# Chunk-wise sums of squares on the Scalar and Vector engines, and new pacing for the side work that prepares the layer-1 memory and token activations

A Trainium2 kernel in Tile, reviewed for correctness before it was run.

## The reference

~~~python
import numpy as np
import jax, jax.numpy as jnp
from jax import lax
D_MODEL = 2048
BATCH = 1
SEQ = 256
DEPTH = 2
CHUNK = 64
LEFT_CHUNKS = 8
BAND = (LEFT_CHUNKS + 1) * CHUNK
HEAD_DIM = 128
N_HEADS_TOTAL = D_MODEL // HEAD_DIM
N_HEADS_MEM = 4
N_HEADS_MAIN = N_HEADS_TOTAL - N_HEADS_MEM
W_MAIN = N_HEADS_MAIN * HEAD_DIM
W_MEM = N_HEADS_MEM * HEAD_DIM
N_MEM = 256
D_FF = 4 * D_MODEL
REL_CLIP = 256
Q_BLOCK = 128
N_A = DEPTH // 2
N_B = DEPTH - N_A
EPS = 1e-6
kernel_name = "yoco_chunked_relpos_stickbreaking_memory_block"
def rms_norm(x, g):
    xf = x.astype(jnp.float32)
    y = xf * lax.rsqrt(jnp.mean(xf * xf, axis=-1, keepdims=True) + EPS)
    return (y * g.astype(jnp.float32)).astype(x.dtype)
def split_heads(t, n_heads):
    return t.reshape(t.shape[:-1] + (n_heads, HEAD_DIM))
def rel_index():
    a = np.arange(CHUNK)[:, None, None]
    i = np.arange(LEFT_CHUNKS + 1)[None, :, None]
    b = np.arange(CHUNK)[None, None, :]
    dist = (LEFT_CHUNKS - i) * CHUNK + a - b
    return (np.clip(dist, -REL_CLIP, REL_CLIP) + REL_CLIP).reshape(CHUNK, BAND)
def chunk_band_attention(q, k, v, rel_table):
    B, S, H, Dh = q.shape
    nc = S // CHUNK
    pad = ((0, 0), (LEFT_CHUNKS, 0), (0, 0), (0, 0), (0, 0))
    qc = q.reshape(B, nc, CHUNK, H, Dh)
    kc = jnp.pad(k.reshape(B, nc, CHUNK, H, Dh), pad)
    vc = jnp.pad(v.reshape(B, nc, CHUNK, H, Dh), pad)
    scale = HEAD_DIM ** -0.5
    scores = jnp.concatenate(
        [jnp.einsum('bnqhd,bnkhd->bhnqk', qc, kc[:, i:i + nc]) for i in range(LEFT_CHUNKS + 1)],
        axis=-1).astype(jnp.float32) * scale
    bias = jnp.transpose(rel_table[jnp.asarray(rel_index())], (2, 0, 1)).astype(jnp.float32)
    chunk_id = np.arange(nc)[:, None]
    offset = np.repeat(np.arange(LEFT_CHUNKS + 1), CHUNK)[None, :]
    valid = jnp.asarray(chunk_id - LEFT_CHUNKS + offset >= 0)
    scores = jnp.where(valid[None, None, :, None, :], scores + bias[None, :, None], -jnp.inf)
    p = jax.nn.softmax(scores, axis=-1).astype(v.dtype)
    p = p.reshape(B, H, nc, CHUNK, LEFT_CHUNKS + 1, CHUNK)
    out = jnp.einsum('bhnqk,bnkhd->bnqhd', p[..., 0, :], vc[:, 0:nc])
    for i in range(1, LEFT_CHUNKS + 1):
        out = out + jnp.einsum('bhnqk,bnkhd->bnqhd', p[..., i, :], vc[:, i:i + nc])
    return out.reshape(B, S, H * Dh)
def stick_breaking_attention(q, k, v):
    B, S, H, Dh = q.shape
    scale = HEAD_DIM ** -0.5
    outs = []
    for s0 in range(0, S, Q_BLOCK):
        s1 = s0 + Q_BLOCK
        z = jnp.einsum('bqhd,bkhd->bhqk', q[:, s0:s1], k[:, :s1]).astype(jnp.float32) * scale
        t_idx = s0 + jnp.arange(Q_BLOCK)[:, None]
        s_idx = jnp.arange(s1)[None, :]
        causal = s_idx < t_idx
        sp = jnp.where(causal, jax.nn.softplus(z), 0.0)
        stick = lax.cumsum(sp, axis=3, reverse=True) - sp
        a = jnp.where(causal, jnp.exp(jax.nn.log_sigmoid(z) - stick), 0.0).astype(v.dtype)
        outs.append(jnp.einsum('bhqk,bkhd->bqhd', a, v[:, :s1]))
    return jnp.concatenate(outs, axis=1).reshape(B, S, H * Dh)
def memory_attention(qm, mem_n, w_kv, g_q, g_k):
    B, S = qm.shape[0], qm.shape[1]
    kv = mem_n @ w_kv
    km = rms_norm(split_heads(kv[..., :W_MEM], N_HEADS_MEM), g_k)
    vm = split_heads(kv[..., W_MEM:], N_HEADS_MEM)
    qm = rms_norm(qm, g_q)
    s = jnp.einsum('bqhd,bkhd->bhqk', qm, km).astype(jnp.float32) * (HEAD_DIM ** -0.5)
    p = jax.nn.softmax(s, axis=-1).astype(vm.dtype)
    return jnp.einsum('bhqk,bkhd->bqhd', p, vm).reshape(B, S, W_MEM)
def sq_relu_mlp(h, g, w_in, w_out):
    return jnp.square(jax.nn.relu(rms_norm(h, g) @ w_in)) @ w_out
def setup_inputs(seed: int = 0) -> dict:
    key = jax.random.key(seed)
    ks = jax.random.split(key, 16)
    f32 = jnp.float32
    nrm = lambda k, shape, s: jax.random.normal(k, shape, f32) * s
    gain = lambda k, shape: 1.0 + 0.05 * jax.random.normal(k, shape, f32)
    return {
        "x": nrm(ks[0], (BATCH, SEQ, D_MODEL), 1.0),
        "mem": nrm(ks[1], (BATCH, N_MEM, D_MODEL), 1.0),
        "norm_attn": gain(ks[2], (DEPTH, D_MODEL)),
        "norm_mem": gain(ks[3], (DEPTH, D_MODEL)),
        "norm_mlp": gain(ks[4], (DEPTH, D_MODEL)),
        "w_in_a": nrm(ks[5], (N_A, D_MODEL, 3 * W_MAIN + W_MEM), D_MODEL ** -0.5),
        "qk_gain_a": gain(ks[6], (N_A, 2, HEAD_DIM)),
        "rel_bias": nrm(ks[7], (N_A, 2 * REL_CLIP + 1, N_HEADS_MAIN), 0.1),
        "norm_kv": gain(ks[8], (D_MODEL,)),
        "w_kv_shared": nrm(ks[9], (D_MODEL, 2 * W_MAIN), D_MODEL ** -0.5),
        "w_q_b": nrm(ks[10], (N_B, D_MODEL, W_MAIN + W_MEM), D_MODEL ** -0.5),
        "w_mem_kv": nrm(ks[11], (DEPTH, D_MODEL, 2 * W_MEM), D_MODEL ** -0.5),
        "qk_gain_mem": gain(ks[12], (DEPTH, 2, HEAD_DIM)),
        "w_o": nrm(ks[13], (DEPTH, D_MODEL, D_MODEL), D_MODEL ** -0.5),
        "w_mlp_in": nrm(ks[14], (DEPTH, D_MODEL, D_FF), D_MODEL ** -0.5),
        "w_mlp_out": nrm(ks[15], (DEPTH, D_FF, D_MODEL), D_FF ** -0.5),
    }
def reference(x, mem, norm_attn, norm_mem, norm_mlp, w_in_a, qk_gain_a, rel_bias,
              norm_kv, w_kv_shared, w_q_b, w_mem_kv, qk_gain_mem, w_o, w_mlp_in, w_mlp_out):
    h = x
    k_sb = None
    v_sb = None
    for layer in range(DEPTH):
        xn = rms_norm(h, norm_attn[layer])
        mem_n = rms_norm(mem, norm_mem[layer])
        if layer < N_A:
            proj = xn @ w_in_a[layer]
            q = rms_norm(split_heads(proj[..., :W_MAIN], N_HEADS_MAIN), qk_gain_a[layer, 0])
            k = rms_norm(split_heads(proj[..., W_MAIN:2 * W_MAIN], N_HEADS_MAIN), qk_gain_a[layer, 1])
            v = split_heads(proj[..., 2 * W_MAIN:3 * W_MAIN], N_HEADS_MAIN)
            y_main = chunk_band_attention(q, k, v, rel_bias[layer])
            qm = proj[..., 3 * W_MAIN:]
        else:
            if layer == N_A:
                kv = rms_norm(h, norm_kv) @ w_kv_shared
                k_sb = split_heads(kv[..., :W_MAIN], N_HEADS_MAIN)
                v_sb = split_heads(kv[..., W_MAIN:], N_HEADS_MAIN)
            proj = xn @ w_q_b[layer - N_A]
            q = split_heads(proj[..., :W_MAIN], N_HEADS_MAIN)
            y_main = stick_breaking_attention(q, k_sb, v_sb)
            qm = proj[..., W_MAIN:]
        y_mem = memory_attention(split_heads(qm, N_HEADS_MEM), mem_n, w_mem_kv[layer],
                                 qk_gain_mem[layer, 0], qk_gain_mem[layer, 1])
        h = h + jnp.concatenate([y_main, y_mem], axis=-1) @ w_o[layer]
        h = h + sq_relu_mlp(h, norm_mlp[layer], w_mlp_in[layer], w_mlp_out[layer])
    return h
_drawn_inputs = setup_inputs
def setup_inputs(seed=0):
    import zlib
    import numpy as np
    out = dict(_drawn_inputs(seed))
    spreads = {}
    factors = {'norm_attn': 3.75,
     'norm_mem': 8.0,
     'qk_gain_a': 5.636,
     'rel_bias': 4.152,
     'norm_kv': 2.882,
     'qk_gain_mem': 8.0}
    for name, (base, spread) in spreads.items():
        noise = np.random.default_rng([zlib.crc32(name.encode()), seed]).standard_normal(out[name].shape)
        drawn = base * np.exp(spread * noise) if base else spread * noise
        out[name] = __import__('jax').numpy.asarray(drawn.astype(out[name].dtype))
    for name, factor in factors.items():
        out[name] = (out[name] * factor).astype(out[name].dtype)
    return out
~~~

## The kernel before

This version passed the check below.

~~~python
from collections import deque
from contextlib import ExitStack
import concourse.bass as bass
import concourse.tile as tile
from concourse import mybir
from concourse.masks import make_identity
from concourse._compat import with_exitstack
F32 = mybir.dt.float32
F32R = mybir.dt.float32r
AF = mybir.ActivationFunctionType
ALU = mybir.AluOpType
AX = mybir.AxisListType
PSUM = bass.MemoryType.PSUM
P = 128
D = 2048
T = 256
KT = D // P
NH = 12
NM = 4
HD = 128
FF = 8192
NCH = FF // D
EPS = 1e-6
QSCALE = HD ** -0.5
MASKED = -3.0e38
REL = 513
G_ATTN0, G_ATTN1, G_MEM0, G_MEM1, G_MLP0, G_MLP1, G_KV = (16 * i for i in range(7))
G_QK = 7 * 16
N_SMALL = G_QK + 6
WO_ORDER = [12, 13, 14, 15] + list(range(12))
AHEAD = 3
FIRST = 4
FIRST_UP = 2
WARM_UP = 4
class InOrder:
    def __init__(self, tc, engine):
        self._tc, self._engine = tc, engine
    def __getattr__(self, name):
        fn = getattr(self._engine, name)
        def call(*args, **kwargs):
            return self._tc.keep_in_program_order(fn(*args, **kwargs))
        return call
class Engines:
    def __init__(self, tc):
        nc = tc.nc
        self.tensor = InOrder(tc, nc.tensor)
        self.vector, self.scalar, self.gpsimd, self.sync = nc.vector, nc.scalar, nc.gpsimd, nc.sync
@with_exitstack
def trunk(
    ctx: ExitStack,
    tc: tile.TileContext,
    x_t: bass.AP,
    mem_t: bass.AP,
    small: bass.AP,
    rel: bass.AP,
    w_in: bass.AP,
    w_mem: bass.AP,
    w_kv_v: bass.AP,
    w_kv_k: bass.AP,
    w_q: bass.AP,
    w_qm: bass.AP,
    w_o: bass.AP,
    w_up: bass.AP,
    w_down: bass.AP,
    out: bass.AP,
):
    nc = Engines(tc)
    const = ctx.enter_context(tc.tile_pool(name="const", bufs=1))
    raws = ctx.enter_context(tc.tile_pool(name="raws", bufs=5))
    his = ctx.enter_context(tc.tile_pool(name="his", bufs=4))
    los = ctx.enter_context(tc.tile_pool(name="los", bufs=4))
    acts = ctx.enter_context(tc.tile_pool(name="acts", bufs=2))
    grp = ctx.enter_context(tc.tile_pool(name="grp", bufs=13))
    wide = ctx.enter_context(tc.tile_pool(name="wide", bufs=6))
    nar = ctx.enter_context(tc.tile_pool(name="nar", bufs=6))
    tiny = ctx.enter_context(tc.tile_pool(name="tiny", bufs=4))
    ps_mm = ctx.enter_context(tc.tile_pool(name="ps_mm", bufs=4, space=PSUM))
    ps_s = ctx.enter_context(tc.tile_pool(name="ps_s", bufs=2, space=PSUM))
    ps_t = ctx.enter_context(tc.tile_pool(name="ps_t", bufs=1, space=PSUM))
    ps_y = ctx.enter_context(tc.tile_pool(name="ps_y", bufs=1, space=PSUM))
    nc.scalar.preload_act_table_set("natural_log_exp_and_others")
    zeros = wide.tile([P, 512], F32, name="zeros", tag="wide")
    nc.vector.memset(zeros[:], 0.0)
    cold = ps_s.tile([P, 512], F32, name="cold", tag="s")
    for _ in range(WARM_UP):
        nc.tensor.matmul(cold[:, :T], zeros[:, :P], zeros[:, :T], start=True, stop=True)
    sm = const.tile([P, N_SMALL], F32, name="sm")
    ident = const.tile([P, P], F32, name="ident")
    make_identity(tc.nc, ident[:])
    ones = const.tile([P, P], F32, name="ones")
    nc.gpsimd.memset(ones[:], 1.0)
    neg_ones = const.tile([P, P], F32, name="neg_ones")
    nc.gpsimd.memset(neg_ones[:], -1.0)
    neg_tri = const.tile([P, P], F32, name="neg_tri")
    nc.gpsimd.affine_select(
        out=neg_tri[:], in_=neg_ones[:], pattern=[[-1, P]], compare_op=ALU.is_ge,
        fill=0.0, base=0, channel_multiplier=1,
    )
    neg_tri_r = const.tile([P, P], F32R, name="neg_tri_r")
    nc.scalar.copy(neg_tri_r[:], neg_tri[:])
    neg_half = const.tile([P, 4], F32, name="neg_half")
    nc.gpsimd.memset(neg_half[:], -0.5)
    stream = []
    prepared = deque()
    state = {"next": 0}
    def prepare():
        i = state["next"]
        if i >= len(stream):
            return
        state["next"] = i + 1
        raw = raws.tile([P, 1024], F32, name=f"raw{i}", tag="raw")
        hi = his.tile([P, 1024], F32R, name=f"hi{i}", tag="hi")
        lo = los.tile([P, 1024], F32R, name=f"lo{i}", tag="lo")
        step = 512 if i < 3 else 1024
        for c in range(0, 1024, step):
            nc.sync.dma_start(raw[:, c : c + step], stream[i][:, c : c + step])
            if i == 0 and c == 0:
                first_tokens()
        for c in range(0, 1024, step):
            part = slice(c, c + step)
            nc.scalar.copy(hi[:, part], raw[:, part])
            nc.vector.tensor_tensor(
                lo[:, part], raw[:, part], hi[:, part].bitcast(F32), op=ALU.subtract
            )
        prepared.append((hi, lo))
    def weights():
        while len(prepared) < AHEAD + 1 and state["next"] < len(stream):
            prepare()
        return prepared.popleft()
    waiting = deque()
    active = []
    clock = {"slot": 0, "last": -99}
    def start_side(g):
        active.append(g)
    def queue_side(g, gap):
        waiting.append((g, gap, clock["slot"] + 5))
    def slot():
        clock["slot"] += 1
        if waiting and clock["slot"] >= max(clock["last"] + waiting[0][1], waiting[0][2]):
            active.append(waiting.popleft()[0])
            clock["last"] = clock["slot"]
        for g in list(active):
            try:
                next(g)
            except StopIteration:
                active.remove(g)
    def finish_side():
        while waiting or active:
            slot()
    def mm(o, lhs, rhs, start, stop):
        nc.tensor.matmul(o, lhs, rhs, start=start, stop=stop)
    def tokens_major(act, evacuate):
        banks = [ps_mm.tile([P, 512], F32, name="acc", tag="acc") for _ in range(2)]
        for half in range(8):
            hi, lo = weights()
            for k2 in range(2):
                kt = 2 * half + k2
                h512 = hi[:, k2 * 512 : (k2 + 1) * 512]
                l512 = lo[:, k2 * 512 : (k2 + 1) * 512]
                for m in range(2):
                    a_hi = act[:, kt, m * P : (m + 1) * P]
                    a_lo = act[:, kt, T + m * P : T + (m + 1) * P]
                    mm(banks[m][:], a_hi, h512, kt == 0, False)
                    mm(banks[m][:], a_hi, l512, False, False)
                    mm(banks[m][:], a_lo, h512, False, kt == KT - 1)
            if half == 7:
                evacuate(banks)
            slot()
    def half_unit(bank, act, order, first, last):
        hi, lo = weights()
        def wide_ones():
            for k8 in range(8):
                w = slice(k8 * P, (k8 + 1) * P)
                mm(
                    bank[:], hi[:, w], act[:, order[k8], :],
                    first and k8 == 0, last and k8 == 7,
                )
        def narrow_ones():
            for k8 in range(8):
                w = slice(k8 * P, (k8 + 1) * P)
                mm(bank[:, T:], lo[:, w], act[:, order[k8], :T], False, False)
        if first:
            wide_ones()
            narrow_ones()
        else:
            narrow_ones()
            wide_ones()
    def one_bank(act, evacuate):
        bank = ps_mm.tile([P, 512], F32, name="acc", tag="acc")
        for half in range(2):
            hi, lo = weights()
            for k8 in range(8):
                kt = 8 * half + k8
                w = slice(k8 * P, (k8 + 1) * P)
                mm(bank[:, :T], hi[:, w], act[:, kt, :T], kt == 0, False)
                mm(bank[:, :T], hi[:, w], act[:, kt, T:], False, False)
                mm(bank[:, :T], lo[:, w], act[:, kt, :T], False, kt == KT - 1)
            if half == 0:
                slot()
        evacuate(bank)
        slot()
    def features_major(act, evacuate, order=tuple(range(KT))):
        bank = ps_mm.tile([P, 512], F32, name="acc", tag="acc")
        half_unit(bank, act, order[:8], True, False)
        slot()
        half_unit(bank, act, order[8:], False, True)
        evacuate(bank)
        slot()
    def halves_first(act, n, evacuate, order=tuple(range(KT)), between=None):
        banks = []
        for _ in range(n):
            bank = ps_mm.tile([P, 512], F32, name="acc", tag="acc")
            half_unit(bank, act, order[:8], True, False)
            banks.append(bank)
            slot()
        if between is not None:
            between()
        for i in range(n):
            half_unit(banks[i], act, order[8:], False, True)
            evacuate(i, banks[i])
            slot()
    def low_part(bank):
        low = nar.tile([P, T], F32, name="low", tag="nar")
        nc.scalar.copy(low[:], bank[:, T:])
        return low
    def pin(ins, pinned=True):
        if pinned:
            tc.keep_in_program_order(ins)
    def split_scaled(dst, kt, src, gain, pinned=False):
        g = sm[:, gain + kt : gain + kt + 1]
        pin(nc.scalar.activation(dst[:, kt, :T], src, AF.Copy, scale=g), pinned)
        pin(
            nc.vector.scalar_tensor_tensor(
                out=dst[:, kt, T:], in0=src, scalar=g, in1=dst[:, kt, :T].bitcast(F32),
                op0=ALU.mult, op1=ALU.subtract,
            ),
            pinned,
        )
    def split_psum(dst, kt, src):
        nc.scalar.copy(dst[:, kt, :T], src)
        nc.vector.tensor_tensor(
            dst[:, kt, T:], src, dst[:, kt, :T].bitcast(F32), op=ALU.subtract
        )
    def add_square(acc, src, first, pinned=False):
        if first:
            pin(nc.gpsimd.tensor_tensor(acc[:], src, src, op=ALU.mult), pinned)
        else:
            sq = nar.tile([P, T], F32, name="sq", tag="nar")
            pin(nc.gpsimd.tensor_tensor(sq[:], src, src, op=ALU.mult), pinned)
            nc.gpsimd.tensor_tensor(acc[:], acc[:], sq[:], op=ALU.add)
    def square_sum(name):
        return const.tile([P, T], F32, name=name, tag="sqsum", bufs=2)
    def token_stats(acc, name):
        ps = ps_y.tile([P, 512], F32, name="stat", tag="y")
        for m in range(2):
            mm(ps[:, 2 * m : 2 * m + 2], acc[:, m * P : (m + 1) * P], ones[:, 0:2], True, True)
        ms = const.tile([P, 4], F32, name=f"ms_{name}")
        nc.vector.tensor_scalar(
            ms[:], ps[:, 0:4], 1.0 / D, EPS, op0=ALU.mult, op1=ALU.add
        )
        r = const.tile([P, 4], F32, name=f"r_{name}")
        nc.gpsimd.tensor_tensor(r[:], ms[:], neg_half[:], op=ALU.pow)
        eps_ms = const.tile([P, 4], F32, name=f"em_{name}")
        nc.vector.tensor_scalar_mul(eps_ms[:], ms[:], EPS)
        return r, eps_ms
    def spread(r, scale, name):
        ps = ps_y.tile([P, 512], F32, name="spread", tag="y")
        for m in range(2):
            dg = nar.tile([P, P], F32, name="dg", tag="nar")
            nc.vector.tensor_scalar_mul(dg[:], ident[:], r[:, 2 * m : 2 * m + 1])
            mm(ps[:, m * P : (m + 1) * P], ones[:], dg[:], True, True)
        rb = const.tile([P, T], F32, name=f"rb_{name}")
        nc.vector.tensor_copy(rb[:], ps[:, :T])
        rbs = const.tile([P, T], F32, name=f"rbs_{name}")
        nc.vector.tensor_scalar_mul(rbs[:], rb[:], scale)
        return rb, rbs
    def inverse_square(acc, name):
        ps = ps_y.tile([P, 512], F32, name="inv", tag="y")
        mm(ps[:, :T], ones[:], acc[:], True, True)
        r2 = const.tile([P, T], F32, name=f"r2_{name}", tag="r2")
        nc.vector.tensor_scalar(r2[:], ps[:, :T], 1.0 / D, EPS, op0=ALU.mult, op1=ALU.add)
        nc.vector.reciprocal(r2[:], r2[:])
        return r2
    def normed_heads(banks, eps_ms, gain, dst):
        def half(m):
            sq = wide.tile([P, 512], F32, name="sqw", tag="wide")
            nc.scalar.activation(sq[:], banks[m][:], AF.Square)
            ss = tiny.tile([P, 4], F32, name="ss", tag="ss")
            nc.vector.tensor_reduce(
                ss[:], sq[:].rearrange("p (h d) -> p h d", d=HD), AX.X, ALU.add
            )
            ms = tiny.tile([P, 4], F32, name="msq", tag="msq")
            nc.vector.tensor_scalar(
                ms[:], ss[:], 1.0 / HD, eps_ms[:, 2 * m : 2 * m + 1], op0=ALU.mult, op1=ALU.add
            )
            s = tiny.tile([P, 4], F32, name="sroot", tag="sroot")
            nc.gpsimd.tensor_tensor(s[:], ms[:], neg_half[:], op=ALU.pow)
            qn = wide.tile([P, 512], F32, name="qn", tag="wide")
            nc.vector.tensor_tensor(
                qn[:].rearrange("p (h d) -> p h d", d=HD),
                banks[m][:].rearrange("p (h d) -> p h d", d=HD),
                s[:].unsqueeze(2).to_broadcast([P, 4, HD]),
                op=ALU.mult,
            )
            return qn
        def side():
            qns = [half(0), half(1)]
            yield
            yield
            for m in range(2):
                yield
                tp = ps_t.tile([P, 512], F32, name="tp", tag="t")
                for j in range(4):
                    nc.tensor.transpose(
                        tp[:, j * P : (j + 1) * P], qns[m][:, j * P : (j + 1) * P], ident[:]
                    )
                nc.scalar.activation(
                    dst.rearrange("p (h t) -> p h t", t=T)[:, :, m * P : (m + 1) * P],
                    tp[:].rearrange("p (h t) -> p h t", t=P),
                    AF.Copy,
                    scale=gain,
                )
        g = side()
        next(g)
        start_side(g)
    def value_heads(banks, r, dst):
        for m in range(2):
            nc.scalar.activation(
                dst[:, m * 512 : (m + 1) * 512], banks[m][:], AF.Copy,
                scale=r[:, 2 * m : 2 * m + 1],
            )
    def heads4(name):
        return grp.tile([P, 1024], F32, name=name, tag="g4")
    def soft_tail(p, spans, rs, vt, j, y, head, ready=None, lag=1):
        for m, (lo, hi) in enumerate(spans):
            nc.vector.tensor_scalar_mul(p[:, lo:hi], p[:, lo:hi], rs[:, m : m + 1])
        n = spans[-1][1]
        tp = None
        blocks = []
        for m, (lo, hi) in enumerate(spans):
            for k in range((hi - lo) // P):
                blocks.append((k, m, lo + k * P))
        blocks.sort()
        for _ in range(lag):
            yield
        tp = ps_t.tile([P, 512], F32, name="tp", tag="t")
        for i, (k, m, c) in enumerate(blocks):
            nc.tensor.transpose(tp[:, i * P : (i + 1) * P], p[:, c : c + P], ident[:])
        pt = wide.tile([P, 512], F32, name="pt", tag="wide")
        nc.scalar.copy(pt[:, :n], tp[:, :n])
        for _ in range(lag):
            yield
        while ready is not None and clock["slot"] < ready.get("v", clock["slot"] + 1) + j:
            yield
        yp = ps_y.tile([P, 512], F32, name="yp", tag="y")
        n0 = sum(1 for b in blocks if b[0] == 0) * P
        v0 = vt[:, j * HD : (j + 1) * HD]
        v1 = vt[:, 512 + j * HD : 512 + (j + 1) * HD]
        mm(yp[:, :T], v0, pt[:, :n0], True, False)
        mm(yp[:, T - (n - n0) : T], v1, pt[:, n0:n], False, True)
        split_psum(y, head, yp[:, :T])
    def mem_head(qm, km, vm, j, y, lag):
        s = ps_s.tile([P, 512], F32, name="s", tag="s")
        k = km[:, j * T : (j + 1) * T]
        for m in range(2):
            q = qm[:, j * T + m * P : j * T + (m + 1) * P]
            mm(s[:, m * T : (m + 1) * T], q, k, True, True)
        nmax = tiny.tile([P, 2], F32, name="nmax", tag="nmax")
        nc.vector.tensor_reduce(
            nmax[:], s[:].rearrange("p (m k) -> p m k", k=T), AX.X, ALU.max, negate=True
        )
        p = wide.tile([P, 512], F32, name="p", tag="wide")
        sums = tiny.tile([P, 2], F32, name="sums", tag="sums")
        for m in range(2):
            nc.scalar.activation(
                p[:, m * T : (m + 1) * T], s[:, m * T : (m + 1) * T], AF.Exp,
                bias=nmax[:, m : m + 1], accum_out=sums[:, m : m + 1],
            )
        rs = tiny.tile([P, 2], F32, name="rs", tag="rs")
        nc.vector.reciprocal(rs[:], sums[:])
        for _ in range(lag):
            yield
        yield from soft_tail(p, [(0, T), (T, 2 * T)], rs, vm, j, y, NH + j, None, lag)
    def band_head(qt, kt_, vt, j, head, y, ready, lag):
        bias = nar.tile([P, T], F32, name="bias", tag="bias", bufs=4)
        nc.sync.dma_start(
            bias[:],
            bass.AP(tensor=rel.tensor, offset=rel.offset + head * REL + 129, ap=[[1, P], [1, T]]),
        )
        nc.gpsimd.memset(bias[0:64, 0:64], MASKED)
        yield
        s = ps_s.tile([P, 512], F32, name="s", tag="s")
        q0 = qt[:, j * T : j * T + P]
        q1 = qt[:, j * T + P : (j + 1) * T]
        mm(s[:, 0:P], q0, kt_[:, j * T : j * T + P], True, True)
        mm(s[:, P : P + T], q1, kt_[:, j * T : (j + 1) * T], True, True)
        ns = wide.tile([P, 512], F32, name="ns", tag="wide")
        nmax = tiny.tile([P, 2], F32, name="nmax", tag="nmax")
        for m, (lo, hi) in enumerate([(0, P), (P, P + T)]):
            n = hi - lo
            nc.vector.tensor_tensor_reduce(
                out=ns[:, lo:hi], in0=s[:, lo:hi], in1=bias[:, n - 1 :: -1] if n < T else bias[:, ::-1],
                scale=-1.0, scalar=-MASKED, op0=ALU.add, op1=ALU.min,
                accum_out=nmax[:, m : m + 1],
            )
        p = ns
        sums = tiny.tile([P, 2], F32, name="sums", tag="sums")
        for m, (lo, hi) in enumerate([(0, P), (P, P + T)]):
            nc.scalar.activation(
                p[:, lo:hi], ns[:, lo:hi], AF.Exp, bias=nmax[:, m : m + 1], scale=-1.0,
                accum_out=sums[:, m : m + 1],
            )
        rs = tiny.tile([P, 2], F32, name="rs", tag="rs")
        nc.vector.reciprocal(rs[:], sums[:])
        for _ in range(lag):
            yield
        yield from soft_tail(p, [(0, P), (P, P + T)], rs, vt, j, y, head, ready, lag)
    def strict(t):
        v = t.rearrange("p (b t) -> p b t", t=P)[:, 0:3:2, :]
        nc.gpsimd.affine_select(
            out=v, in_=v, pattern=[[0, 2], [1, P]], compare_op=ALU.is_gt, fill=0.0, base=0,
            channel_multiplier=-1,
        )
    def stick_head(q, kt_, vt, j, head, y, lags):
        N = T + P
        z = ps_s.tile([P, 512], F32, name="z", tag="s")
        def zmm(o, lhs, rhs, start, stop):
            nc.tensor.matmul(o, lhs, rhs, start=start, stop=stop, skip_group_check=True)
        k0 = kt_[:, j * T : j * T + P]
        k1 = kt_[:, j * T + P : (j + 1) * T]
        zmm(z[:, :T], k0, q[:], True, False)
        zmm(z[:, T:N], k1, q[:, P:], False, True)
        e = wide.tile([P, 512], F32, name="e", tag="wide")
        nc.scalar.activation(e[:, :N], z[:, :N], AF.Abs)
        nc.scalar.activation(e[:, :N], e[:, :N], AF.Exp, scale=-1.0)
        nc.scalar.activation(e[:, :N], e[:, :N], AF.Ln, bias=1.0)
        sp = wide.tile([P, 512], F32, name="sp", tag="wide")
        nc.vector.scalar_tensor_tensor(
            out=sp[:, :N], in0=z[:, :N], scalar=0.0, in1=e[:, :N], op0=ALU.max, op1=ALU.add
        )
        strict(sp[:, :N])
        sp_hi = wide.tile([P, 512], F32R, name="sp_hi", tag="wide_r", bufs=2)
        nc.scalar.copy(sp_hi[:, :N], sp[:, :N])
        sp_lo = wide.tile([P, 512], F32R, name="sp_lo", tag="wide_r", bufs=2)
        nc.vector.tensor_tensor(
            sp_lo[:, :N], sp[:, :N], sp_hi[:, :N].bitcast(F32), op=ALU.subtract
        )
        for _ in range(lags[0]):
            yield
        zmm(z[:, :N], neg_tri_r[:], sp_hi[:, :N], False, False)
        zmm(z[:, :N], neg_tri_r[:], sp_lo[:, :N], False, False)
        zmm(z[:, P:T], neg_ones[:], sp[:, T:N], False, True)
        a = wide.tile([P, 512], F32, name="a", tag="wide")
        nc.scalar.activation(a[:, :N], z[:, :N], AF.Exp)
        strict(a[:, :N])
        for _ in range(lags[1]):
            yield
        yp = ps_y.tile([P, 512], F32, name="yp", tag="y")
        mm(yp[:, :T], vt[:, j * HD : (j + 1) * HD], a[:, :T], True, False)
        mm(yp[:, P:T], vt[:, 512 + j * HD : 512 + (j + 1) * HD], a[:, T:N], False, True)
        split_psum(y, head, yp[:, :T])
    def new_act(name):
        return acts.tile([P, KT, 2 * T], F32R, name=name, tag="act")
    def load_tokens(src, name, queue):
        chunks = []
        for c in range(4):
            t = heads4(f"{name}{c}")
            pin(queue.dma_start(t[:], src[c]))
            chunks.append(t)
        return lambda kt: chunks[kt // 4][:, (kt % 4) * T : (kt % 4 + 1) * T]
    def wide_group(w):
        stream.extend(w[h] for h in range(8))
    for l in range(2):
        for g in range(2):
            wide_group(w_mem[l, g])
    wide_group(w_in[9])
    for i in range(3):
        for part in (0, 1, 2):
            wide_group(w_in[3 * part + i])
    def wo_stream(l):
        first = range(FIRST)
        for h in range(2):
            for o in first:
                stream.append(w_o[l, o, h])
        for o in range(FIRST, KT):
            for h in range(2):
                stream.append(w_o[l, o, h])
    def mlp_stream(l):
        for c in range(NCH):
            n = FIRST_UP if c == 0 else 0
            for h in range(2):
                for f in range(n):
                    stream.append(w_up[l, c * KT + f, h])
            for f in range(n, KT):
                for h in range(2):
                    stream.append(w_up[l, c * KT + f, h])
            for o in range(KT):
                for h in range(2):
                    stream.append(w_down[l, o, 2 * c + h])
    wo_stream(0)
    mlp_stream(0)
    for g in range(3):
        wide_group(w_kv_v[g])
    for h in range(NH):
        for u in range(2):
            stream.append(w_kv_k[h, u])
    wide_group(w_qm[0])
    for h in range(NH):
        for u in range(2):
            stream.append(w_q[h, u])
    wo_stream(1)
    mlp_stream(1)
    def spaced(fn, n, per, start=0):
        for i in range(start, n, per):
            for k in range(i, min(i + per, n)):
                fn(k)
            yield
    def delayed(g, n):
        for _ in range(n):
            yield
        yield from g
    def later(fn, n):
        def side():
            for _ in range(n):
                yield
            fn()
            yield
        start_side(side())
    mem_c = [heads4(f"memc{c}") for c in range(4)]
    def mem(kt):
        return mem_c[kt // 4][:, (kt % 4) * T : (kt % 4 + 1) * T]
    mg0 = new_act("mg0")
    mem_sq = square_sum("mem_sq")
    def mem_split(kt):
        split_scaled(mg0, kt, mem(kt), G_MEM0)
    def first_tokens():
        nc.sync.dma_start(sm[:], small)
        nc.sync.dma_start(mem_c[0][:, :512], mem_t[0, :, :512])
    prepare()
    nc.sync.dma_start(mem_c[0][:, 512:], mem_t[0, :, 512:])
    for kt in range(4):
        mem_split(kt)
    prepare()
    nc.sync.dma_start(mem_c[1][:], mem_t[1])
    prepare()
    mem_split(4)
    mem_split(5)
    prepare()
    nc.sync.dma_start(mem_c[2][:], mem_t[2])
    def mem_load():
        nc.sync.dma_start(mem_c[3][:], mem_t[3])
    later(mem_load, 1)
    start_side(spaced(mem_split, KT, 2, start=6))
    start_side(spaced(lambda kt: add_square(mem_sq, mem(kt), kt == 0), KT, 2))
    mg1 = new_act("mg1")
    start_side(delayed(spaced(lambda kt: split_scaled(mg1, kt, mem(kt), G_MEM1, True), KT, 2), 6))
    mstat = {}
    xg = None
    xs = None
    def mem_stat_side():
        mstat["r"], mstat["em"] = token_stats(mem_sq, "mem")
        yield
    start_side(delayed(mem_stat_side(), 11))
    km, vm = [], []
    for l, mg in enumerate((mg0, mg1)):
        if l == 1:
            xg = new_act("xg")
            start_side(spaced(lambda kt: split_scaled(xg, kt, xs(kt), G_ATTN0, True), KT, 2))
        k_, v_ = heads4(f"km{l}"), heads4(f"vm{l}")
        g = G_QK + 2 * (1 + l) + 1
        tokens_major(
            mg,
            lambda b, k_=k_, g=g: later(
                lambda: normed_heads(b, mstat["em"], sm[:, g : g + 1], k_[:]), 6 if l == 0 else 0
            ),
        )
        if l == 0:
            xs = load_tokens(x_t, "xc", nc.sync)
            x_sq = square_sum("x_sq")
            start_side(delayed(spaced(lambda kt: add_square(x_sq, xs(kt), kt == 0, True), KT, 1), 6))
        tokens_major(mg, lambda b, v_=v_: value_heads(b, mstat["r"], v_))
        km.append(k_)
        vm.append(v_)
    gq = const.tile([P, 3], F32, name="gq")
    for i in range(3):
        nc.vector.tensor_scalar_mul(
            gq[:, i : i + 1], sm[:, G_QK + 2 * i : G_QK + 2 * i + 1], QSCALE
        )
    def out_proj(l, y, resid, done):
        def evac(o, bank):
            low = low_part(bank)
            r = resid(o)
            low2 = nar.tile([P, T], F32, name="low2", tag="nar")
            nc.gpsimd.tensor_tensor(low2[:], low[:], r, op=ALU.add)
            nc.vector.tensor_tensor(r, bank[:, :T], low2[:], op=ALU.add)
            done(o)
        halves_first(y, FIRST, evac, WO_ORDER, finish_side)
        for o in range(FIRST, KT):
            features_major(y, lambda b, o=o: evac(o, b), WO_ORDER)
    def mlp(l, xg_, sq, h, done):
        inv = {}
        def inverse():
            inv["r2"] = inverse_square(sq, f"mlp{l}")
        later(inverse, 4)
        for c in range(NCH):
            hid = new_act(f"hid{l}_{c}")
            def up(f, bank):
                low = low_part(bank)
                t = nar.tile([P, T], F32, name="up", tag="nar")
                nc.vector.tensor_tensor(t[:], bank[:, :T], low[:], op=ALU.add)
                a = nar.tile([P, T], F32, name="upsq", tag="nar")
                nc.vector.scalar_tensor_tensor(
                    out=a[:], in0=t[:], scalar=0.0, in1=t[:], op0=ALU.max, op1=ALU.mult
                )
                nc.scalar.copy(hid[:, f, :T], a[:])
                nc.gpsimd.tensor_tensor(
                    hid[:, f, T:], a[:], hid[:, f, :T].bitcast(F32), op=ALU.subtract
                )
            n = FIRST_UP if c == 0 else 0
            halves_first(xg_, n, up)
            for f in range(n, KT):
                features_major(xg_, lambda b, f=f: up(f, b))
            def down(o, bank):
                low = low_part(bank)
                t = nar.tile([P, T], F32, name="dn", tag="nar")
                nc.vector.tensor_tensor(t[:], bank[:, :T], low[:], op=ALU.add)
                nc.gpsimd.tensor_tensor(t[:], t[:], inv["r2"][:], op=ALU.mult)
                nc.gpsimd.tensor_tensor(h(o), h(o), t[:], op=ALU.add)
                if c == NCH - 1:
                    done(o)
            def down_last(o, bank):
                t = nar.tile([P, T], F32, name="dn", tag="nar")
                nc.vector.tensor_tensor(t[:], bank[:, :T], inv["r2"][:], op=ALU.mult)
                nc.vector.tensor_tensor(h(o), h(o), t[:], op=ALU.add)
                done(o)
            for o in range(KT):
                if l == 1 and c == NCH - 1 and o == KT - 1:
                    one_bank(hid, lambda b, o=o: down_last(o, b))
                else:
                    features_major(hid, lambda b, o=o: down(o, b))
    def x_stat_side():
        yield
        mstat["xr"], mstat["xem"] = token_stats(x_sq, "x")
    start_side(x_stat_side())
    qm = heads4("qm0")
    tokens_major(xg, lambda b: normed_heads(b, mstat["xem"], gq[:, 1:2], qm[:]))
    y = new_act("y0")
    for j in range(NM):
        queue_side(mem_head(qm, km[0], vm[0], j, y, 2), 4)
    for i in range(3):
        q_, k_, v_ = heads4(f"q{i}"), heads4(f"k{i}"), heads4(f"v{i}")
        tokens_major(xg, lambda b: normed_heads(b, mstat["xem"], gq[:, 0:1], q_[:]))
        tokens_major(
            xg, lambda b: normed_heads(b, mstat["xem"], sm[:, G_QK + 1 : G_QK + 2], k_[:])
        )
        ready = {}
        for j in range(4):
            queue_side(band_head(q_, k_, v_, j, 4 * i + j, y, ready, 1), 2 if i < 2 else 1)
        def values(b, v_=v_, ready=ready):
            value_heads(b, mstat["xr"], v_)
            ready["v"] = clock["slot"] + 2
        tokens_major(xg, values)
    def stored(src, name):
        return load_tokens(src, name, nc.scalar)
    h = stored(x_t, "h")
    mg = {}
    def after_attn(l, gain):
        mg["xg"] = new_act(f"mlpx{l}")
        mg["sq"] = square_sum(f"mlpsq{l}")
        def done(o):
            split_scaled(mg["xg"], o, h(o), gain)
            add_square(mg["sq"], h(o), o == 0)
        return done
    out_proj(0, y, h, after_attn(0, G_MLP0))
    kvx = {}
    def to_b(o):
        if o == 0:
            kvx["xg"] = new_act("kvx")
            kvx["sq"] = square_sum("kvsq")
        split_scaled(kvx["xg"], o, h(o), G_KV)
        add_square(kvx["sq"], h(o), o == 0)
    mlp(0, mg["xg"], mg["sq"], h, to_b)
    qx = new_act("qx")
    start_side(spaced(lambda kt: split_scaled(qx, kt, h(kt), G_ATTN1, True), KT, 1))
    bst = {}
    def b_stat_side():
        yield
        yield
        yield
        bst["r"], bst["em"] = token_stats(kvx["sq"], "b")
        yield
        yield
        bst["rb"], bst["rbs"] = spread(bst["r"], QSCALE, "b")
    start_side(b_stat_side())
    vb, kb = [], []
    for g in range(3):
        v_ = heads4(f"vb{g}")
        tokens_major(kvx["xg"], lambda b: value_heads(b, bst["r"], v_))
        vb.append(v_)
    def scaled(bank, dst, rb):
        low = low_part(bank)
        t = nar.tile([P, T], F32, name="sc", tag="nar")
        nc.vector.tensor_tensor(t[:], bank[:, :T], low[:], op=ALU.add)
        nc.gpsimd.tensor_tensor(dst, t[:], rb[:], op=ALU.mult)
    for g in range(3):
        kb.append(heads4(f"kb{g}"))
    for hd in range(NH):
        dst = kb[hd // 4][:, (hd % 4) * T : (hd % 4 + 1) * T]
        features_major(kvx["xg"], lambda b: scaled(b, dst, bst["rb"]))
    qm = heads4("qm1")
    tokens_major(qx, lambda b: normed_heads(b, bst["em"], gq[:, 2:3], qm[:]))
    y = new_act("y1")
    for hd in range(NH):
        q = nar.tile([P, T], F32, name=f"qb{hd}", tag="qb", bufs=3)
        features_major(qx, lambda b: scaled(b, q[:], bst["rbs"]))
        wait, *lags = (1, 2, 2) if hd < NH - 2 else (0, 2, 2) if hd < NH - 1 else (0, 2, 1)
        start_side(delayed(stick_head(q, kb[hd // 4], vb[hd // 4], hd % 4, hd, y, lags), wait))
        if hd in (1, 3, 5, 7):
            j = hd // 2
            start_side(mem_head(qm, km[1], vm[1], j, y, 2))
    out_proj(1, y, h, after_attn(1, G_MLP1))
    def store(o):
        nc.sync.dma_start(out[o], h(o))
    mlp(1, mg["xg"], mg["sq"], h, store)
def _columns(v):
    return v.reshape(KT, P).T
def _wide(w):
    k, n = w.shape
    return w.reshape(8, 2, P, n // 512, 512).transpose(3, 0, 2, 1, 4).reshape(n // 512, 8, P, 1024)
def _narrow(w, order=None):
    k, n = w.shape
    t = w.reshape(k // P, P, n // P, P)
    if order is not None:
        t = t[order]
    return t.reshape(k // 1024, 8, P, n // P, P).transpose(3, 0, 2, 1, 4).reshape(n // P, k // 1024, P, 1024)
def _tokens(x):
    return x.T.reshape(4, 4, P, T).transpose(0, 2, 1, 3).reshape(4, P, 1024)
def kernel(**inputs):
    import numpy as np
    import concourse.bacc as bacc
    from concourse.bass_utils import run_bass_kernel_spmd
    a = {k: np.asarray(v) for k, v in inputs.items()}
    W = NH * HD
    small = np.concatenate(
        [_columns(a["norm_attn"][0]), _columns(a["norm_attn"][1])]
        + [_columns(a["norm_mem"][0]), _columns(a["norm_mem"][1])]
        + [_columns(a["norm_mlp"][0]), _columns(a["norm_mlp"][1]), _columns(a["norm_kv"])]
        + [a["qk_gain_a"][0].T, a["qk_gain_mem"][0].T, a["qk_gain_mem"][1].T],
        axis=1,
    )
    kv = a["w_kv_shared"]
    given = {
        "x_t": _tokens(a["x"][0]),
        "mem_t": _tokens(a["mem"][0]),
        "small": small,
        "rel": a["rel_bias"][0].T,
        "w_in": _wide(a["w_in_a"][0]),
        "w_mem": np.stack([_wide(w) for w in a["w_mem_kv"]]),
        "w_kv_v": _wide(kv[:, W:]),
        "w_kv_k": _narrow(kv[:, :W]),
        "w_q": _narrow(a["w_q_b"][0][:, :W]),
        "w_qm": _wide(a["w_q_b"][0][:, W:]),
        "w_o": np.stack([_narrow(w, WO_ORDER) for w in a["w_o"]]),
        "w_up": np.stack([_narrow(w) for w in a["w_mlp_in"]]),
        "w_down": np.stack([_narrow(w) for w in a["w_mlp_out"]]),
    }
    given = {f"in_{k}": np.ascontiguousarray(v) for k, v in given.items()}
    nc = bacc.Bacc("TRN2", target_bir_lowering=False, num_devices=1)
    args = [
        nc.dram_tensor(k, v.shape, mybir.dt.from_np(v.dtype), kind="ExternalInput").ap()
        for k, v in given.items()
    ]
    out = nc.dram_tensor("out_t", (KT, P, T), F32, kind="ExternalOutput").ap()
    with tile.TileContext(nc, schedule_with_timeline_sim=True) as tc:
        trunk(tc, *args, out)
    r = run_bass_kernel_spmd(nc, [given], core_ids=[0])
    got = np.asarray(r.results[0]["out_t"])
    return np.ascontiguousarray(got.reshape(D, T).T)[None]
~~~

## The change

The sums of squares behind the memory and token RMS statistics move off GPSIMD. Each 1024-column chunk is squared in one Scalar activation, folded over its four k-tiles by one Vector reduction, and added to the accumulator. The side generators that split `mg1` and `xg` are slowed to one k-tile per slot, so that Scalar and Vector work spreads evenly behind the matmuls. The statistics step moves one slot later to follow the new squares.

~~~diff
--- before.py
+++ after.py
@@ -247,8 +247,27 @@
         else:
             sq = nar.tile([P, T], F32, name="sq", tag="nar")
             pin(nc.gpsimd.tensor_tensor(sq[:], src, src, op=ALU.mult), pinned)
             nc.gpsimd.tensor_tensor(acc[:], acc[:], sq[:], op=ALU.add)
+    def chunk_squares(acc, chunk, c, pinned=False):
+        sq = grp.tile([P, 1024], F32, name="sqc", tag="g4")
+        pin(nc.scalar.activation(sq[:], chunk, AF.Square), pinned)
+        yield
+        part = acc if c == 0 else nar.tile([P, T], F32, name="sqp", tag="nar")
+        pin(
+            nc.vector.tensor_reduce(
+                part[:], sq[:].rearrange("p (k t) -> p t k", t=T), AX.X, ALU.add
+            ),
+            pinned,
+        )
+        if c > 0:
+            pin(nc.vector.tensor_tensor(acc[:], acc[:], part[:], op=ALU.add), pinned)
+        yield
+    def all_squares(acc, chunks, gap, pinned=False):
+        for c in range(4):
+            yield from chunk_squares(acc, chunks(c), c, pinned)
+            for _ in range(gap):
+                yield
     def square_sum(name):
         return const.tile([P, T], F32, name=name, tag="sqsum", bufs=2)
     def token_stats(acc, name):
         ps = ps_y.tile([P, 512], F32, name="stat", tag="y")
@@ -466,9 +485,9 @@
         for c in range(4):
             t = heads4(f"{name}{c}")
             pin(queue.dma_start(t[:], src[c]))
             chunks.append(t)
-        return lambda kt: chunks[kt // 4][:, (kt % 4) * T : (kt % 4 + 1) * T]
+        return lambda kt, n=1: chunks[kt // 4][:, (kt % 4) * T : (kt % 4 + n) * T]
     def wide_group(w):
         stream.extend(w[h] for h in range(8))
     for l in range(2):
         for g in range(2):
@@ -550,23 +569,23 @@
     def mem_load():
         nc.sync.dma_start(mem_c[3][:], mem_t[3])
     later(mem_load, 1)
     start_side(spaced(mem_split, KT, 2, start=6))
-    start_side(spaced(lambda kt: add_square(mem_sq, mem(kt), kt == 0), KT, 2))
+    start_side(delayed(all_squares(mem_sq, lambda c: mem_c[c][:], 0, True), 3))
     mg1 = new_act("mg1")
-    start_side(delayed(spaced(lambda kt: split_scaled(mg1, kt, mem(kt), G_MEM1, True), KT, 2), 6))
+    start_side(delayed(spaced(lambda kt: split_scaled(mg1, kt, mem(kt), G_MEM1, True), KT, 1), 8))
     mstat = {}
     xg = None
     xs = None
     def mem_stat_side():
         mstat["r"], mstat["em"] = token_stats(mem_sq, "mem")
         yield
-    start_side(delayed(mem_stat_side(), 11))
+    start_side(delayed(mem_stat_side(), 12))
     km, vm = [], []
     for l, mg in enumerate((mg0, mg1)):
         if l == 1:
             xg = new_act("xg")
-            start_side(spaced(lambda kt: split_scaled(xg, kt, xs(kt), G_ATTN0, True), KT, 2))
+            start_side(spaced(lambda kt: split_scaled(xg, kt, xs(kt), G_ATTN0, True), KT, 1))
         k_, v_ = heads4(f"km{l}"), heads4(f"vm{l}")
         g = G_QK + 2 * (1 + l) + 1
         tokens_major(
             mg,
@@ -576,9 +595,9 @@
         )
         if l == 0:
             xs = load_tokens(x_t, "xc", nc.sync)
             x_sq = square_sum("x_sq")
-            start_side(delayed(spaced(lambda kt: add_square(x_sq, xs(kt), kt == 0, True), KT, 1), 6))
+            start_side(delayed(all_squares(x_sq, lambda c: xs(4 * c, 4), 1, True), 10))
         tokens_major(mg, lambda b, v_=v_: value_heads(b, mstat["r"], v_))
         km.append(k_)
         vm.append(v_)
     gq = const.tile([P, 3], F32, name="gq")
~~~

## The check

The check is the build for the chip, then a run in the instruction-level simulator with its race detector on. The run must end, and the outputs must be finite and agree with the reference within bounds. The ways it can end:

A. it passes
B. a data race: two accesses to the same memory (SBUF, PSUM or DRAM) that nothing orders, a PSUM bank conflict among them
C. a semaphore race: a wait that different increments can meet, or an increment or clear that is not ordered with a wait and can change what the wait sees
D. deadlock or hang: instructions wait on each other for ever, whether the build finds the cycle, the simulator stops, or the run times out
E. NaN or inf turns up in an output or on the way
F. wrong values: finite, but they differ from the reference by more than the check allows
G. a read of memory that was never written or still holds another tile's data, or an access out of bounds
H. the build refuses the kernel: no space, an operand or instruction that the hardware rules do not allow, or a check of the builder such as low-precision accumulation
I. the chip stops the program with an error

## The review, before the run

The new schedule rests on slot counts, because Tile orders only what the code traces. A read traced before its write gets no dependency on that write. Every `tokens_major` call makes eight `slot()` calls, each one after the matmuls of its half. Layer 0 of the memory loop therefore covers slots 1-16 and layer 1 covers slots 17-32.

**`mem_sq`: safe.**
- `mem_load` runs at slot 2.
- `delayed(all_squares(...), 3)` squares chunks at slots 4, 6, 8 and 10 and reduces them at 5, 7, 9 and 11.
- `delayed(mem_stat_side(), 12)` reads the sum at slot 13.
- The `later(..., 6)` registered before slot 8 calls `normed_heads` at slot 14, when `mstat["em"]` exists. `value_heads` is called just before slot 16.

**`x_sq`: safe.** The side starts after slot 8 with delay 10. Squares fall at slots 19, 22, 25 and 28, and the last reduction at 29. `x_stat_side` starts after slot 32. `xs(4 * c, 4)` slices exactly chunk `c`.

**`mg1`: the place that deserves the least trust.** The line is `delayed(spaced(lambda kt: split_scaled(mg1, kt, mem(kt), G_MEM1, True), KT, 1), 8)`.
- Eight nexts are spent on the delay, so k-tile 0 is written at slot 9 and k-tile `k` at slot 9 + k. K-tile 15 is written at slot 24.
- In layer 1's first `tokens_major(mg, ...)`, half `h` is traced before slot 17 + h and reads k-tiles 2h and 2h + 1.
- By then slots up to 16 + h have run, so k-tiles up to 7 + h exist. The condition is 2h + 1 <= 7 + h, which gives h <= 6.
- At h = 7 the matmuls read k-tiles 14 and 15, but only 0-14 are written. `act[:, 15, ...]`, both high and low halves, is read before slot 24 writes it.
- The old pacing, two per slot after delay 6, finished at slot 14.

No later ordering repairs this. The tensor engine is kept in program order, and the late write of k-tile 15 waits for the early read as an ordinary write-after-read. It is therefore neither a race nor a deadlock.

`mg1` is the second tile of the two-slot `acts` pool, so it gets a slot no earlier tile used. Those bytes were never written, and the simulator holds NaN there. The NaN would enter both `acc` banks, then `km1`, then layer 1's memory heads and the output.

**`xg`: safe.** It starts after slot 16 at one per slot, so k-tile 15 lands at slot 32. Its first reader is the `qm0` projection, traced after slot 32. It takes `mg0`'s slot, whose last reader is before slot 16.

**`g4` slots, 13: safe.** When the fourth memory `sqc` is written at slot 10, four `memc`, four `xc` and that `sqc` are live, nine in all. At slot 19 the count is also about nine: `memc2`, `memc3`, four `xc`, `km0`, `vm0` and one `sqc`. Each `sqc` is freed by the next slot's reduction, so no cycle forms.

**Shapes and numerics: safe.** `"p (k t) -> p t k"` gives [P, 256, 4], and `AX.X` folds the four k-tiles into [P, 256]. Chunk 0 reduces straight into `acc`, so the accumulator is never read unset. Everything is fp32 in SBUF, and `sqp` uses the six-slot `nar` tag briefly.

**PSUM: unchanged in structure.** Two `km0` banks stay held until the slot-14 normalisation, while `vm0` takes the other two of four.

The remaining doubt is how the failure is reported: as a read of unwritten memory or as the NaN it yields. The first event is the read.

A 4%, B 1%, C 1%, D 3%, E 41%, F 2%, G 46%, H 1%, I 1%.

Forecast: G

## The result

The version read memory that it had not written, or went out of bounds.

~~~text
RuntimeError: Attempt to read data for sbuf tensor mg1_174 (id: 32) accessed memory that's uninitialized
~~~

## The repair

A later version passed the same check. Against the failing version:

~~~diff
--- before.py
+++ after.py
@@ -572,7 +572,7 @@
     start_side(spaced(mem_split, KT, 2, start=6))
     start_side(delayed(all_squares(mem_sq, lambda c: mem_c[c][:], 0, True), 3))
     mg1 = new_act("mg1")
-    start_side(delayed(spaced(lambda kt: split_scaled(mg1, kt, mem(kt), G_MEM1, True), KT, 1), 8))
+    start_side(delayed(spaced(lambda kt: split_scaled(mg1, kt, mem(kt), G_MEM1, True), KT, 1), 6))
     mstat = {}
     xg = None
     xs = None
~~~

## Why

The fault is one line of side-work pacing:

`start_side(delayed(spaced(lambda kt: split_scaled(mg1, kt, mem(kt), G_MEM1, True), KT, 1), 8))`

Nothing ties this generator to the matmuls that consume `mg1`. It advances once per `slot()` call. A read depends on a write only if the write is traced before the read.

**Writer.** `delayed(..., 8)` spends the first eight calls of `next` on bare yields. `spaced(..., KT, 1)` then writes one k-tile per call. K-tile k is therefore written in slot 9 + k: k-tile 0 in slot 9 and k-tile 15 in slot 24.

**Reader.** No `slot()` runs before the memory loop. Each `tokens_major` call makes eight, each after the matmuls of its half. Layer 0's two calls use slots 1 to 16. Layer 1's first call, the one that produces `km1`, traces half h after slot 16 + h and before slot 17 + h. Half h reads k-tiles 2h and 2h + 1.

**The collision.** When half h is traced, k-tiles 0 to 7 + h exist. The reads need 2h + 1 <= 7 + h, so h <= 6. Half 7 fails by one k-tile: it reads 14, which was written in slot 23, and 15, which is not written until slot 24, after that half's matmuls.

`InOrder` keeps the tensor engine's instructions in program order. The later write of k-tile 15 is, to the tracer, a write after a read, so it is held behind the matmul.

`acts` has `bufs=2` and `mg1` is its second tile, so its slot had no earlier owner. The bytes had never been written, hence "accessed memory that's uninitialized" on `mg1_174`.

The old line wrote two k-tiles per slot after six idle ones and finished in slot 14, before layer 1 began. The change halved the rate and also added two slots of delay.

**The repair** changes only the delay, 8 to 6. K-tile k now lands in slot 7 + k and k-tile 15 in slot 22. Half h sees k-tiles up to 9 + h, and 2h + 1 <= 9 + h holds for every h up to 7. All writes of `mg1` are traced before their reads, so this is a cure and not a silenced check. One slot is left over at the last half. By the same count a delay of 7 would just suffice (not run).

**Unrelated lines.** `chunk_squares`, `all_squares`, the `n=1` parameter in `load_tokens`, the statistics delay of 12, the `x_sq` delay of 10 and the one-per-slot split of `xg` all remain in the version that passed. `xg` tolerates the slower rate because its sixteen writes fill slots 17 to 32 and its first reader is traced after slot 32.

**Not settled.** The message names the tensor but not the k-tile or the instruction. K-tile 15 follows from the count and from the fact that shifting only this delay made the check pass.

## On a chip

The read would be just as early on a chip, since the code traces it before the write and the write is held behind it; the matmuls would take whatever bytes lay in that part of `mg1`, and `km1` and layer 1's memory heads would be computed from them; nothing shown says that the chip would report it. This rests on the code alone: no chip run is shown, and nothing shown says what unwritten SBUF holds there.

## The review in hindsight

The review was right, and the deciding step was to put both sides of `mg1` on one slot count: "The condition is 2h + 1 <= 7 + h, which gives h <= 6." Counting the eight idle `next` calls exactly, rather than judging the pacing as roughly early enough, exposed a shortfall of a single k-tile.

Two further steps narrowed the letter. It noted that the tensor engine stays in program order and that the late write waits for the early read, which ruled out a race and a deadlock. It also noted that `mg1` takes the second slot of a two-slot pool, which made the bytes unwritten rather than another tile's.

The places it closed with counts (`mem_sq`, `x_sq`, `xg` and the `g4` slots) stayed unchanged in the version that passed.

Its one loose end was splitting 46 to 41 between the refused read and the NaN that the read would yield. The simulator stopped at the read itself, so the path it described through the `acc` banks to the output was never reached.

## What to carry to other kernels

When side work is paced by a slot counter, write down for each piece the slot that produces it and the slot that consumes it, and check the last piece as well as the first. A producer slower than its consumer can start well ahead and still be overtaken at the end: here one k-tile per slot against two, with a lead of eight, fell one short. When a change alters both rate and delay, redo the inequality with both new numbers. Automatic dependency tracking cannot help if the read is traced before the write.
